# A change to a kernel

A Trainium2 kernel in Tile. Each change is traced through the code before it is run; then its result is given, and at the end why.

## The inputs

From the reference program:

~~~python
D_MODEL = 1024
BATCH = 1
SEQ = 256
DEPTH = 1
HEAD_DIM = 64
MIX_WIDTH = D_MODEL
RWKV_WIDTH = MIX_WIDTH // 2
MOBA_WIDTH = MIX_WIDTH - RWKV_WIDTH
RWKV_HEADS = RWKV_WIDTH // HEAD_DIM
MOBA_HEADS = MOBA_WIDTH // HEAD_DIM
DECAY_LORA = max(32, int(round(1.8 * D_MODEL ** 0.5 / 32)) * 32)
AAA_LORA = max(32, int(round(1.8 * D_MODEL ** 0.5 / 32)) * 32)
GATE_LORA = max(32, int(round(0.6 * D_MODEL ** 0.8 / 32)) * 32)
RWKV_LN_EPS = 64e-5
RWKV_PROJ = 3 * RWKV_WIDTH + DECAY_LORA + AAA_LORA + GATE_LORA
MOBA_PROJ = 3 * MOBA_WIDTH
IN_COLS = RWKV_PROJ + MOBA_PROJ
MOBA_BLOCK = 256
MOBA_TOPK = 3
MOBA_QUERY_CHUNK = 16
N_EXPERTS = 32
TOP_K = 4
D_FF = D_MODEL
SWIGLU_LIMIT = 7.0
SWIGLU_ALPHA = 1.702
EXPERT_ROWS = 128
NORM_EPS = 1e-6
kernel_name = 'hybrid_rwkv7_moba_moe_adaln_block'
~~~

The reference program's inputs, by name, type and shape:

~~~text
x: float32 [1, 256, 1024]
c: float32 [1, 1024]
w_ada: float32 [1, 1024, 6144]
b_ada: float32 [1, 6144]
norm1_g: float32 [1, 1024]
w_in: float32 [1, 1024, 3360]
rwkv_mu: float32 [1, 1824]
rwkv_w0: float32 [1, 512]
rwkv_w_up: float32 [1, 64, 512]
rwkv_a0: float32 [1, 512]
rwkv_a_up: float32 [1, 64, 512]
rwkv_g_up: float32 [1, 160, 512]
rwkv_k_k: float32 [1, 512]
rwkv_k_a: float32 [1, 512]
rwkv_r_k: float32 [1, 8, 64]
rwkv_ln_g: float32 [1, 512]
rwkv_ln_b: float32 [1, 512]
q_norm_g: float32 [1, 64]
k_norm_g: float32 [1, 64]
w_out: float32 [1, 1024, 1024]
norm2_g: float32 [1, 1024]
w_router: float32 [1, 1024, 32]
b_router: float32 [1, 32]
w_gate_up: float32 [1, 32, 1024, 2048]
b_gate_up: float32 [1, 32, 2048]
w_down: float32 [1, 32, 1024, 1024]
b_down: float32 [1, 32, 1024]
~~~

## The kernel

This version passes the check below. Parts that the changes do not touch are left out, as marked.

~~~python
import math
from contextlib import ExitStack
import numpy as np
import concourse.bass as bass
import concourse.tile as tile
from concourse import mybir
from concourse.bass import ds
import concourse._compat as _compat
def _warn_once_fixed(msg, *args, **kwargs):
    kwargs.pop("level", None)
_compat.warn_once_per_call_stack = _warn_once_fixed
_compat.log.warn_once_per_call_stack = _warn_once_fixed
bass.log.warn_once_per_call_stack = _warn_once_fixed
F32 = mybir.dt.float32
I32 = mybir.dt.int32
AF = mybir.ActivationFunctionType
ALU = mybir.AluOpType
AX = mybir.AxisListType
PSUM = bass.MemoryType.PSUM
D = 1024
T = 256
KC = 8
NE = 32
SL = 64
DECAY = math.exp(-0.5)
NORM_EPS = 1e-6
LN_EPS = 64e-5
_CST = {}
def _consts():
    cols = []
    def put(name, a):
        a = np.asarray(a, np.float32)
        _CST[name] = (sum(x.shape[1] for x in cols), a.shape[1])
        cols.append(a)
    p = np.arange(128)
    s = p % 64
    j = np.arange(64)
    put("ident", np.eye(128))
    put("tri", (p[:, None] < p[None, :]))
    put("iota", np.broadcast_to(j[None, :], (128, 64)))
    put("ones", np.ones((128, 1)))
    strict = (s[:, None] < j[None, :]).astype(np.float32)
    incl = (s[:, None] <= j[None, :]).astype(np.float32)
    lo = (p < 64)[:, None]
    put("mgb", np.where(lo, np.hstack([strict, incl]), np.hstack([incl, strict])))
    put("mkg", np.where(lo, np.hstack([incl, strict]), np.hstack([strict, incl])))
    for l in range(1, 6):
        b = 2 ** l
        m = (s[:, None] // (2 * b) == j[None, :] // (2 * b)) & ((s // b) % 2 == 1)[:, None] & ((j // b) % 2 == 0)[None, :]
        put(f"lev{l}", -m.astype(np.float32))
    put("lev0", -((s[:, None] % 2 == 1) & (j[None, :] == s[:, None] - 1)).astype(np.float32))
    put("id64", (s[:, None] == j[None, :]))
    k = np.arange(256)
    d2 = (k[None, :] - 128 - p[:, None]).astype(np.float32)
    d1 = (np.arange(128)[None, :] - p[:, None]).astype(np.float32)
    dd = np.hstack([d2, d1])
    put("dist", np.where(dd > 0, np.float32(-1e30), dd))
    put("reset", np.broadcast_to((k % 64 != 0)[None, :], (128, 256)))
    put("blk", (p[:, None] // 64 == p[None, :] // 64))
    put("blk2", (p[:, None] // 64 == np.arange(2)[None, :]))
    return np.ascontiguousarray(np.hstack(cols))
_CONST = _consts()
NKEEP = 128 + 128 + 64 + 1
NU = 22
_ROWS = {}
_n = 0
for _name, _r in (("c", 8), ("norm1_g", 8), ("norm2_g", 8), ("rwkv_mu", 15), ("rwkv_w0", 4), ("rwkv_a0", 4),
                  ("rwkv_k_k", 4), ("rwkv_k_a", 4), ("rwkv_r_k", 4), ("q_norm_g", 1), ("k_norm_g", 1)):
    _ROWS[_name] = (_n, _r)
    _n += _r
NROW = _n
def body(ctx, tc, cst, x, c, w_ada, b_ada, norm1_g, w_in, rwkv_mu, rwkv_w0, rwkv_w_up, rwkv_a0, rwkv_a_up, rwkv_g_up,
         rwkv_k_k, rwkv_k_a, rwkv_r_k, rwkv_ln_g, rwkv_ln_b, q_norm_g, k_norm_g, w_out, norm2_g, w_router, b_router,
         w_gate_up, b_gate_up, w_down, b_down, out, dbg=None, stop=99):
    nc = tc.nc
    mm = nc.tensor.matmul
    tr = nc.tensor.transpose
    act = nc.scalar.activation
    V = nc.vector
    G = nc.gpsimd
    cp = ctx.enter_context(tc.tile_pool(name="cp", bufs=1))
    up = ctx.enter_context(tc.tile_pool(name="up", bufs=NU))
    sm = ctx.enter_context(tc.tile_pool(name="sm", bufs=2))
    pp = ctx.enter_context(tc.tile_pool(name="pp", bufs=1, space=PSUM))
    def U(name):
        return up.tile([128, 2048], F32, name=name, tag="u")
    def S2(name, dims=None):
        t = sm.tile([128, 512], F32, name=name, tag="s2", bufs=8)
        return t
    def PA(name):
        return pp.tile([128, 2, 512], F32, name=name, tag="A", bufs=2)
    def PB(name):
        return pp.tile([128, 512], F32, name=name, tag="B", bufs=4)
    def dump(name, t):
        if dbg is not None and name in dbg:
            nc.gpsimd.dma_start(out=dbg[name], in_=t)
    def dram(ap, offset, dims):
        return bass.AP(tensor=ap.tensor, offset=ap.offset + offset, ap=dims)
    X = U("X").rearrange("p (t d) -> p t d", t=2)
    for t in range(2):
        nc.sync.dma_start(out=X[:, t, :], in_=x[0, t * 128:(t + 1) * 128, :])
    CK = cp.tile([128, NKEEP], F32, name="cst_k")
    CH = U("cst_h")
    pack = cp.tile([128, 128], F32, name="pack")
    V.memset(pack, 0.0)
    nc.scalar.dma_start(out=CK, in_=cst[:, 0:NKEEP])
    nc.scalar.dma_start(out=CH[:, 0:cst.shape[1] - NKEEP], in_=cst[:, NKEEP:])
    for name, ap in (("c", c), ("norm1_g", norm1_g), ("norm2_g", norm2_g), ("rwkv_mu", rwkv_mu), ("rwkv_w0", rwkv_w0),
                     ("rwkv_a0", rwkv_a0), ("rwkv_k_k", rwkv_k_k), ("rwkv_k_a", rwkv_k_a), ("rwkv_r_k", rwkv_r_k)):
        r0, n = _ROWS[name]
        size = int(np.prod(ap.shape))
        full = size // 128
        nc.scalar.dma_start(out=pack[r0:r0 + full, :], in_=dram(ap, 0, [[128, full], [1, 128]]))
        if size % 128:
            nc.scalar.dma_start(out=pack[r0 + full:r0 + full + 1, 0:size % 128],
                                in_=dram(ap, full * 128, [[128, 1], [1, size % 128]]))
    for name, ap in (("q_norm_g", q_norm_g), ("k_norm_g", k_norm_g)):
        nc.scalar.dma_start(out=pack[_ROWS[name][0]:_ROWS[name][0] + 1, :].rearrange("p (a b) -> p a b", a=2),
                            in_=dram(ap, 0, [[64, 1], [0, 2], [1, 64]]))
    def cc(name, lo=0, n=None):
        o, w = _CST[name]
        b = o + lo
        e = o + (w if n is None else lo + n)
        return CK[:, b:e] if o < NKEEP else CH[:, b - NKEEP:e - NKEEP]
    ident = cc("ident")
    ones = cc("ones")
    plan = []
    def q(name, fills):
        plan.append((name, fills))
    def ada(g, k):
        return lambda t: nc.sync.dma_start(out=t, in_=w_ada[0, k * 128:(k + 1) * 128, g * 2048:(g + 1) * 2048])
    for k in range(KC):
        q(("ada", 0, k), ada(0, k))
    def win(c0, w):
        def f(t):
            nc.sync.dma_start(out=t.rearrange("p (k n) -> p k n", k=KC)[:, :, 0:w],
                              in_=w_in[0, :, c0:c0 + w].rearrange("(k p) n -> p k n", p=128))
        return f
    def winm(c0, h):
        def f(t):
            nc.sync.dma_start(out=t.rearrange("p (k n) -> p k n", k=4),
                              in_=w_in[0, h * 512:(h + 1) * 512, c0:c0 + 512].rearrange("(k p) n -> p k n", p=128))
        return f
    for name, c0 in (("lo", 1536), ("k0", 512), ("k1", 768), ("r0", 0), ("r1", 256), ("v0", 1024), ("v1", 1280)):
        q(("win", name), win(c0, 256))
    for i, name in enumerate("qkv"):
        for h in range(2):
            q(("winm", name, h), winm(1824 + 512 * i, h))
    for g in (1, 2):
        for k in range(KC):
            q(("ada", g, k), ada(g, k))
    def wom(i):
        return lambda t: nc.sync.dma_start(out=t.rearrange("p (k n) -> p k n", k=2),
                                           in_=w_out[0, 512 + 256 * i:768 + 256 * i, :].rearrange("(k p) n -> p k n", p=128))
    def wor(i):
        def f(t):
            for half in range(2):
                hh = 1 - half
                nc.sync.dma_start(
                    out=t[:, half * 1024:(half + 1) * 1024],
                    in_=dram(w_out, (4 * i + hh) * 64 * D, [[128 * D, 2], [D, 64], [1, D]]))
        return f
    for i in range(2):
        q(("wo", "m", i), wom(i))
    for i in range(2):
        q(("wo", "r", i), wor(i))
    def gu(e, k):
        return lambda t: nc.sync.dma_start(out=t, in_=w_gate_up[0, e, k * 128:(k + 1) * 128, :])
    def dn(e, i):
        return lambda t: nc.sync.dma_start(out=t.rearrange("p (k n) -> p k n", k=2),
                                           in_=w_down[0, e, i * 256:(i + 1) * 256, :].rearrange("(k p) n -> p k n", p=128))
    for e in range(NE):
        for k in range(KC):
            q(("gu", e, k), gu(e, k))
        if e:
            for i in range(4):
                q(("dn", e - 1, i), dn(e - 1, i))
    for i in range(4):
        q(("dn", NE - 1, i), dn(NE - 1, i))
    S = {"next": 0, "head": 2, "peak": 2}
    W = {}
    def load_next():
        name, f = plan[S["next"]]
        t = U("w_" + "_".join(str(z) for z in name))
        f(t)
        W[name] = t
        S["next"] += 1
    def pump():
        while S["next"] < len(plan) and len(W) + max(S["head"], S["peak"]) < NU:
            load_next()
    def done(name):
        W.pop(name)
        pump()
    def need(name):
        while name not in W:
            assert len(W) + S["head"] < NU, ("no slot", name)
            load_next()
        return W[name]
    def take(name):
        S["head"] += 1
        assert len(W) + S["head"] <= NU, (name, S, list(W))
        return U(name)
    def drop(n=1, peak=None):
        S["head"] -= n
        if peak is not None:
            S["peak"] = peak
        pump()
    S["peak"] = 16
    pump()
    wm = take("wm")
# ... lines 211 to 215 left out
    nc.scalar.dma_start(out=wg[0:32, 1, :], in_=rwkv_g_up[0, 128:160, :])
    wx = wm[:, 1536:1792].rearrange("p (k n) -> p k n", k=KC)
    nc.scalar.dma_start(out=wx, in_=w_in[0, :, 1792:1824].rearrange("(k p) n -> p k n", p=128))
    lor = take("lor")
# ... lines 220 to 228 left out
    wr = cp.tile([128, KC, NE], F32, name="wr")
    nc.scalar.dma_start(out=wr, in_=w_router[0].rearrange("(k p) n -> p k n", p=128))
    br = cp.tile([128, NE], F32, name="br")
    nc.scalar.dma_start(out=br, in_=dram(b_router, 0, [[0, 128], [1, NE]]))
    bgu = cp.tile([128, 512], F32, name="bgu")
    for i in range(4):
        nc.scalar.dma_start(out=bgu[32 * i:32 * i + 32, :], in_=b_gate_up[0, :, i * 512:(i + 1) * 512])
    pk = PB("pk")
    tr(pk[:, 0:128], pack, ident)
    par = cp.tile([128, 128], F32, name="par")
    V.tensor_copy(par, pk[:, 0:128])
    def pr(name, i=0):
        return par[:, _ROWS[name][0] + i:_ROWS[name][0] + i + 1]
    def prs(name):
        r0, n = _ROWS[name]
        return par[:, r0:r0 + n]
    sc = cp.tile([128, KC], F32, name="sc")
    act(sc, prs("c"), AF.Sigmoid)
    V.tensor_tensor(out=sc, in0=sc, in1=prs("c"), op=ALU.mult)
    omu = cp.tile([128, 15], F32, name="omu")
    V.tensor_scalar(omu, prs("rwkv_mu"), -1.0, 1.0, op0=ALU.mult, op1=ALU.add)
    oka = cp.tile([128, 4], F32, name="oka")
    V.tensor_scalar(oka, prs("rwkv_k_a"), -1.0, 1.0, op0=ALU.mult, op1=ALU.add)
    qg = cp.tile([128, 1], F32, name="qg")
    V.tensor_scalar(qg, pr("q_norm_g"), 0.125, None, op0=ALU.mult)
    mhalf = cp.tile([128, 1], F32, name="mhalf")
    V.memset(mhalf, -0.5)
    def mods(g):
        a = take(f"acc{g}")
        G.memset(a, 0.0)
        nc.scalar.dma_start(out=a[0:1, :], in_=b_ada[0:1, g * 2048:(g + 1) * 2048])
        for k in range(KC):
            w = need(("ada", g, k))
            V.scalar_tensor_tensor(a, w, sc[:, k:k + 1], a, op0=ALU.mult, op1=ALU.add)
            done(("ada", g, k))
        return a
    def columns(a, lo, n, name):
        ps = PB("pcol")
        for i in range(n):
            mm(ps[:, i:i + 1], a[:, lo + i * 128:lo + (i + 1) * 128], ones, start=True, stop=True)
        r = cp.tile([128, n], F32, name=name)
        V.tensor_copy(r, ps[:, 0:n])
        return r
    def rms(t, src, dst):
        ss = sm.tile([128, 2], F32, name="rss")
        act(dst, src, AF.Square, accum_out=ss[:, 0:1])
        V.tensor_scalar(ss[:, 0:1], ss[:, 0:1], 1.0 / D, NORM_EPS, op0=ALU.mult, op1=ALU.add)
        G.tensor_tensor(out=ss[:, 1:2], in0=ss[:, 0:1], in1=mhalf, op=ALU.pow)
        V.tensor_scalar(dst, src, ss[:, 1:2], None, op0=ALU.mult)
    hT = take("hT").rearrange("p (k t) -> p k t", k=KC)
    xn = take("xn").rearrange("p (t d) -> p t d", t=2)
    for t in range(2):
# ... lines 281 to 296 left out
    A1 = cp.tile([128, KC], F32, name="A1")
# ... lines 298 to 305 left out
    def project(dst, lhs, mcol, rows=128, ps=None):
        ps = PB("pj")
        for k in range(KC):
            mm(ps[0:rows, 0:256], lhs(k), hT[:, k, :], start=(k == 0), stop=(k == KC - 1))
        sh = shifts[nsh[0] % 2]
        nsh[0] += 1
        act(sh[0:rows, 1:257], ps[0:rows, 0:256], AF.Copy, scale=pr("rwkv_mu", mcol)[0:rows])
        V.scalar_tensor_tensor(dst, ps[0:rows, 0:256], omu[0:rows, mcol:mcol + 1], sh[0:rows, 0:256], op0=ALU.mult, op1=ALU.add)
    def wv(name):
        return need(("win", name)).rearrange("p (k n) -> p k n", k=KC)
    KR = take("kr").rearrange("p (a b t) -> p a b t", a=2, b=4)
    kraw, r = KR[:, 0], KR[:, 1]
    VS = take("vs").rearrange("p (a b t) -> p a b t", a=2, b=4)
    v, sg = VS[:, 0], VS[:, 1]
    AB = take("ab").rearrange("p (a b t) -> p a b t", a=2, b=4)
# ... lines 321 to 333 left out
        ps = PA("pz")
# ... lines 335 to 344 left out
    CE = take("ce").rearrange("p (a b t) -> p a b t", a=2, b=4)
    cs, En = CE[:, 0], CE[:, 1]
    EB = take("eb").rearrange("p (a b t) -> p a b t", a=2, b=4)
# ... lines 348 to 351 left out
    lbias = cp.tile([128, 1], F32, name="lbias")
    V.memset(lbias, 8.0 * math.log(2.0))
    for i in range(2):
        ps = PB("pn")
# ... lines 356 to 358 left out
        act(o, o, AF.Ln, scale=65536.0)
    for i in range(2):
        o = rn[:, 2 * i:2 * i + 2, :]
        act(o, o, AF.Exp, scale=-0.5, bias=lbias)
# ... lines 363 to 381 left out
    BK = take("bk").rearrange("p (b c a n) -> p b c a n", a=2, b=4, c=4)
    hs = [slice(0, 64), slice(64, 128)]
    KRG = [take(f"krg{h}").rearrange("p (b c n) -> p b c n", b=4, c=4) for h in range(2)]
# ... lines 385 to 392 left out
    V.tensor_tensor(out=kp, in0=kp, in1=kraw, op=ALU.mult)
    V.tensor_tensor(out=aa, in0=aa, in1=kk, op=ALU.mult)
# ... lines 395 to 409 left out
    drk = cp.tile([128, 4, 2], F32, name="drk")
    for p in range(4):
        V.tensor_scalar(drk[:, p, :], cc("blk2"), pr("rwkv_r_k", p), None, op0=ALU.mult)
    dec = cp.tile([128, 4, 4], F32, name="dec")
# ... lines 414 to 418 left out
    bon = cp.tile([128, 4, 4], F32, name="bon")
    ps = PB("pbon")
# ... lines 421 to 428 left out
    BV = take("bv").rearrange("p (a c b n) -> p a c b n", a=2, c=4, b=4)
    bv, ysb = BV[:, 0], BV[:, 1]
    for i in range(2):
        ps = PB("pvt")
# ... lines 433 to 448 left out
    XZ = take("xz").rearrange("p (a n) -> p a n", a=2)
    Xi = XZ[:, 0, :].rearrange("p (b g c n) -> p b g c n", b=4, g=2, c=2)
    Zi = XZ[:, 1, :].rearrange("p (h b n) -> p h b n", h=2, b=8)
    YT = take("yt").rearrange("p (a n) -> p a n", a=2)
    Yi = YT[:, 0, :].rearrange("p (b g h n) -> p b g h n", b=4, g=2, h=2)
    TT = YT[:, 1, :].rearrange("p (b c n) -> p b c n", b=4, c=4)
    GB = take("gb").rearrange("p (b c n) -> p b c n", b=4, c=4)
    SB = take("sb").rearrange("p (b c h n) -> p b c h n", b=4, c=4, h=2)
    for i in range(4):
        ps = PB("pg")
# ... lines 459 to 461 left out
        V.tensor_tensor(out=GB[:, i], in0=ps.rearrange("p (c n) -> p c n", c=4), in1=cc("mgb")[:, None, :].to_broadcast([128, 4, 128]), op=ALU.mult)
    for i in range(2):
        ps = PB("pa0")
# ... lines 465 to 469 left out
        V.tensor_tensor(out=xv, in0=ps.rearrange("p (c n) -> p c n", c=8), in1=cc("lev0")[:, None, :].to_broadcast([128, 8, 64]), op=ALU.mult)
        V.tensor_tensor(out=xv, in0=xv, in1=cc("id64")[:, None, :].to_broadcast([128, 8, 64]), op=ALU.add)
    for i in range(4):
        ps = PB("pg")
# ... lines 474 to 481 left out
        ps = PB("psb")
# ... lines 483 to 486 left out
    def flip():
        for i in range(2):
            ps = PB("pyt")
            for j in range(4):
                p, g = 2 * i + j // 2, j % 2
                tr(ps[:, j * 128:(j + 1) * 128], Xi[:, p, g, :, :].rearrange("p c n -> p (c n)"), ident)
            act(Yi[:, 2 * i:2 * i + 2].rearrange("p b g h n -> p (b g h n)"), ps, AF.Copy)
# ... lines 494 to 520 left out
        ps = PB("ptt")
# ... lines 522 to 539 left out
    for c_ in range(4):
# ... lines 541 to 556 left out
        if c_ < 3:
            pst = PB("pst")
            for p in range(4):
                for hh in range(2):
                    mm(pst[hs[hh], p * 64:p * 64 + 64], SB[:, p, c_, hh, :], RS2[:, p, c_, hh, :], start=True, stop=True)
            for hh in range(2):
                pv = pst[hs[hh], 0:256].rearrange("p (b n) -> p b n", b=4)
                o = RS1[hs[hh], :, c_ + 1, hh, :]
                V.tensor_tensor(out=o, in0=pv, in1=RS1[hs[hh], :, c_, hh, :], op=ALU.add)
                V.tensor_tensor(out=o, in0=o, in1=dec[hs[hh], c_, :, None].to_broadcast([64, 4, 64]), op=ALU.mult)
        for p in range(4):
            for hh in range(2):
                mm(psw[hs[1 - hh], hh, p * 64:p * 64 + 64], GB[hs[hh], p, c_, ro[hh]:ro[hh] + 64], RS2[hs[hh], p, c_, hh, :], start=False, stop=True, skip_group_check=True)
        y = ysb[:, c_]
        act(y[64:128], psw[64:128, 0, 0:256].rearrange("p (b n) -> p b n", b=4), AF.Copy)
        V.tensor_copy(y[0:64], psw[0:64, 1, 0:256].rearrange("p (b n) -> p b n", b=4))
        st = sm.tile([128, 3, 4], F32, name="gst")
        ysq = S2("ysq")[:, 0:256].rearrange("p (b n) -> p b n", b=4)
        V.tensor_reduce(out=st[:, 0, :], in_=y, axis=AX.X, op=ALU.add)
        V.scalar_tensor_tensor(y, st[:, 0, :, None].to_broadcast([128, 4, 64]), -1.0 / 64, y, op0=ALU.mult, op1=ALU.add)
        act(ysq, y, AF.Square)
        V.tensor_reduce(out=st[:, 1, :], in_=ysq, axis=AX.X, op=ALU.add)
        V.tensor_scalar(st[:, 1, :], st[:, 1, :], 1.0 / 64, LN_EPS, op0=ALU.mult, op1=ALU.add)
        G.tensor_tensor(out=st[:, 2, :], in0=st[:, 1, :], in1=mhalf.to_broadcast([128, 4]), op=ALU.pow)
        V.tensor_tensor(out=y, in0=y, in1=st[:, 2, :, None].to_broadcast([128, 4, 64]), op=ALU.mult)
        V.tensor_tensor(out=y, in0=y, in1=lng, op=ALU.mult)
        V.tensor_tensor(out=y, in0=y, in1=bv[:, c_], op=ALU.add)
        ps = PB("pyo")
        for b_ in range(2):
            tr(ps[:, b_ * 128:(b_ + 1) * 128], y[:, 2 * b_:2 * b_ + 2, :].rearrange("p b n -> p (b n)"), ident)
        tok = slice(c_ * 64, c_ * 64 + 64)
        V.tensor_tensor(out=yT[:, :, :, tok], in0=ps[:, 0:256].rearrange("p (b h t) -> p b h t", b=2, h=2), in1=gT[:, :, :, tok], op=ALU.mult)
    dump("yT", yT)
    drop(10, peak=9)
    if stop <= 1:
        return
    QK = take("qk").rearrange("p (a t n) -> p a t n", a=2, t=2)
    MV = take("mv").rearrange("p (a t n) -> p a t n", a=2, t=2)
    vt, msq = MV[:, 0], MV[:, 1]
    QKT = take("qkt").rearrange("p (a b t) -> p a b t", a=2, b=4)
    mst = cp.tile([128, 2, 2, 8], F32, name="mst")
    for i, name in enumerate("qkv"):
        ps = [PB("pm0"), PB("pm1")]
        for k in range(KC):
            w = need(("winm", name, k // 4)).rearrange("p (k n) -> p k n", k=4)
            for t in range(2):
                mm(ps[t], hT[:, k, t * 128:(t + 1) * 128], w[:, k % 4, :], start=(k == 0), stop=(k == KC - 1))
            if k % 4 == 3:
                done(("winm", name, k // 4))
        for t in range(2):
            if i == 2:
                act(vt[:, t, :], ps[t], AF.Copy)
            else:
                act(QK[:, i, t, :], ps[t], AF.Copy)
                act(msq[:, t, :], ps[t], AF.Square)
                V.tensor_reduce(out=mst[:, t, i, :], in_=msq[:, t, :].rearrange("p (h n) -> p h n", h=8), axis=AX.X, op=ALU.add)
                V.tensor_scalar(mst[:, t, i, :], mst[:, t, i, :], 1.0 / 64, NORM_EPS, op0=ALU.mult, op1=ALU.add)
                G.tensor_tensor(out=mst[:, t, i, :], in0=mst[:, t, i, :], in1=mhalf.to_broadcast([128, 8]), op=ALU.pow)
                qv = QK[:, i, t, :].rearrange("p (h n) -> p h n", h=8)
                V.tensor_tensor(out=qv, in0=qv, in1=mst[:, t, i, :, None].to_broadcast([128, 8, 64]), op=ALU.mult)
                pt = PB("pqt")
                for p in range(4):
                    tr(pt[:, p * 128:(p + 1) * 128], QK[:, i, t, p * 128:(p + 1) * 128], ident)
                act(QKT[:, i, :, t * 128:(t + 1) * 128], pt.rearrange("p (b t) -> p b t", b=4), AF.Copy,
                    scale=(qg if i == 0 else pr("k_norm_g")))
    drop(2)
    ym = take("ym").rearrange("p (a b t) -> p a b t", a=2, b=4)[:, 0]
    for p in range(4):
        ps = PA("ps")
        for hh in range(2):
            h = hs[hh]
            mm(ps[:, hh, 0:256], QKT[h, 0, p, 128:256], QKT[h, 1, p, :], start=True, stop=True)
            mm(ps[:, hh, 256:384], QKT[h, 0, p, 0:128], QKT[h, 1, p, 0:128], start=True, stop=True)
        po = PB("po")
        for hh in range(2):
            hd = 2 * p + hh
            pb = S2("prob")
            sm_ = sm.tile([128, 6], F32, name="smx")
            V.scalar_tensor_tensor(pb[:, 0:384], cc("dist"), 2.0 ** -(hd + 1), ps[:, hh, 0:384], op0=ALU.mult, op1=ALU.add)
            for qc, sl_ in enumerate((slice(256, 384), slice(0, 256))):
                V.tensor_reduce(out=sm_[:, qc:qc + 1], in_=pb[:, sl_], axis=AX.X, op=ALU.max)
            V.tensor_scalar(sm_[:, 0:2], sm_[:, 0:2], -1.0, None, op0=ALU.mult)
            for qc, sl_ in enumerate((slice(256, 384), slice(0, 256))):
                act(pb[:, sl_], pb[:, sl_], AF.Exp, bias=sm_[:, qc:qc + 1], accum_out=sm_[:, 2 + qc:3 + qc])
            V.reciprocal(sm_[:, 4:6], sm_[:, 2:4])
            for qc, sl_ in enumerate((slice(256, 384), slice(0, 256))):
                V.tensor_scalar(pb[:, sl_], pb[:, sl_], sm_[:, 4 + qc:5 + qc], None, op0=ALU.mult)
            pt = PB("ppt")
            tr(pt[:, 0:128], pb[:, 256:384], ident)
            tr(pt[:, 128:256], pb[:, 0:128], ident)
            tr(pt[:, 256:384], pb[:, 128:256], ident)
            PT = S2("PT")
            act(PT[:, 0:384], pt[:, 0:384], AF.Copy)
            mm(po[hs[hh], 0:256], vt[:, 0, hd * 64:(hd + 1) * 64], PT[:, 0:256], start=True, stop=False, skip_group_check=True)
            mm(po[hs[hh], 128:256], vt[:, 1, hd * 64:(hd + 1) * 64], PT[:, 256:384], start=False, stop=True, skip_group_check=True)
        V.tensor_copy(ym[:, p, :], po[:, 0:256])
    dump("ym", ym)
    drop(3)
    if stop <= 2:
        return
    a1 = mods(1)
    s2 = columns(a1, 1024, 8, "s2")
    GA = take("ga").rearrange("p (a n) -> p a n", a=2)
    for n in range(2):
        ps = PB("pg1")
        mm(ps, ones.to_broadcast([128, 128]), a1[:, n * 512:(n + 1) * 512], start=True, stop=True)
        act(GA[:, 0, n * 512:(n + 1) * 512], ps, AF.Copy)
    drop(1)
    a2 = mods(2)
    c2 = columns(a2, 0, 8, "c2")
    A2 = cp.tile([128, KC], F32, name="A2")
    V.scalar_tensor_tensor(A2, c2, 1.0, prs("norm2_g"), op0=ALU.add, op1=ALU.mult)
    for n in range(2):
        ps = PB("pg1")
        mm(ps, ones.to_broadcast([128, 128]), a2[:, 1024 + n * 512:1024 + (n + 1) * 512], start=True, stop=True)
        act(GA[:, 1, n * 512:(n + 1) * 512], ps, AF.Copy)
    drop(1)
    g1, g2 = GA[:, 0], GA[:, 1]
    bd = take("bd")[0:32, 0:1024]
    nc.scalar.dma_start(out=bd, in_=b_down[0])
    g2z = cp.tile([128, 512], F32, name="g2z")
    V.tensor_copy(g2z[0:64], g2[0:64, 0:512])
    V.tensor_copy(g2z[64:128], g2[64:128, 512:1024])
    V.tensor_tensor(out=bd, in0=bd, in1=g2[0:32, :], op=ALU.mult)
    def wout(kind, t, lhs):
        for n in range(2):
            ps = PB("pwo")
            for i in range(4):
                w = need(("wo", kind, i // 2)).rearrange("p (k n) -> p k n", k=2)
                mm(ps, lhs(i, t), w[:, i % 2, n * 512:(n + 1) * 512], start=(i == 0), stop=(i == 3))
            ot = S2("ot")
            V.tensor_tensor(out=ot, in0=ps, in1=g1[:, n * 512:(n + 1) * 512], op=ALU.mult)
            xs = X[:, t, n * 512:(n + 1) * 512]
            G.tensor_tensor(out=xs, in0=xs, in1=ot, op=ALU.add)
    for t in range(2):
        wout("m", t, lambda i, t: ym[:, i, t * 128:(t + 1) * 128])
    for i in range(2):
        done(("wo", "m", i))
    for t in range(2):
        wout("r", t, lambda i, t: yT[:, i // 2, i % 2, t * 128:(t + 1) * 128])
    for i in range(2):
        done(("wo", "r", i))
    dump("x1", X)
    drop(2, peak=6)
    xn2 = take("xn2").rearrange("p (t d) -> p t d", t=2)
    h2 = take("h2").rearrange("p (k t) -> p k t", k=KC)
    for t in range(2):
        rms(t, X[:, t, :], xn2[:, t, :])
        for h in range(2):
            ps = PB("pxt2")
            for i in range(4):
                k = h * 4 + i
                tr(ps[:, i * 128:(i + 1) * 128], xn2[:, t, k * 128:(k + 1) * 128], ident)
            for i in range(4):
                k = h * 4 + i
                o = h2[:, k, t * 128:(t + 1) * 128]
                if i % 2:
                    act(o, ps[:, i * 128:(i + 1) * 128], AF.Identity, scale=A2[:, k:k + 1], bias=s2[:, k:k + 1])
                else:
                    V.tensor_scalar(o, ps[:, i * 128:(i + 1) * 128], A2[:, k:k + 1], s2[:, k:k + 1], op0=ALU.mult, op1=ALU.add)
    rt = cp.tile([128, 2, 6, NE], F32, name="rt")
    lg, msk, tmp, wt_, rk = (rt[:, :, i, :] for i in range(5))
    rs_ = cp.tile([128, 2, 16], F32, name="rs_")
    for t in range(2):
        ps = PB("plg")
        for k in range(KC):
            mm(ps[:, 0:NE], h2[:, k, t * 128:(t + 1) * 128], wr[:, k, :], start=(k == 0), stop=(k == KC - 1))
        V.tensor_tensor(out=lg[:, t, :], in0=ps[:, 0:NE], in1=br, op=ALU.add)
        v8 = rs_[:, t, 0:8]
        V.max(out=v8, in_=lg[:, t, :])
        V.tensor_scalar(msk[:, t, :], lg[:, t, :], v8[:, 3:4], None, op0=ALU.is_gt)
        V.tensor_reduce(out=rs_[:, t, 8:9], in_=msk[:, t, :], axis=AX.X, op=ALU.add)
        V.tensor_scalar(rs_[:, t, 9:10], rs_[:, t, 8:9], -1.0, 4.5, op0=ALU.mult, op1=ALU.add)
        V.tensor_scalar(tmp[:, t, :], lg[:, t, :], v8[:, 3:4], None, op0=ALU.is_equal)
        V.tensor_tensor_scan(wt_[:, t, :], ones.to_broadcast([128, NE]), tmp[:, t, :], 0.0, op0=ALU.mult, op1=ALU.add)
        V.tensor_scalar(wt_[:, t, :], wt_[:, t, :], rs_[:, t, 9:10], None, op0=ALU.is_lt)
        V.tensor_tensor(out=tmp[:, t, :], in0=tmp[:, t, :], in1=wt_[:, t, :], op=ALU.mult)
        V.tensor_tensor(out=msk[:, t, :], in0=msk[:, t, :], in1=tmp[:, t, :], op=ALU.add)
        V.tensor_scalar(rs_[:, t, 10:11], v8[:, 0:1], -1.0, None, op0=ALU.mult)
        act(wt_[:, t, :], lg[:, t, :], AF.Exp, bias=rs_[:, t, 10:11])
        V.scalar_tensor_tensor(wt_[:, t, :], wt_[:, t, :], 1.0, msk[:, t, :], op0=ALU.mult, op1=ALU.mult, accum_out=rs_[:, t, 11:12])
        V.reciprocal(rs_[:, t, 12:13], rs_[:, t, 11:12])
        V.tensor_scalar(wt_[:, t, :], wt_[:, t, :], rs_[:, t, 12:13], None, op0=ALU.mult)
        ps = PB("prk")
        if t:
            mm(ps[:, 0:NE], ones.to_broadcast([128, 128]), msk[:, 0, :], start=True, stop=False)
        mm(ps[:, 0:NE], cc("tri"), msk[:, t, :], start=(t == 0), stop=True)
        V.tensor_scalar(rk[:, t, :], ps[:, 0:NE], 1000.0, None, op0=ALU.add)
        V.tensor_tensor(out=rk[:, t, :], in0=rk[:, t, :], in1=msk[:, t, :], op=ALU.mult)
        V.tensor_scalar(rk[:, t, :], rk[:, t, :], -1000.0, None, op0=ALU.add)
        ps = PB("pwt")
        tr(ps[0:NE, 0:128], wt_[:, t, :], ident)
        wT = S2("wT")[0:NE, 0:128]
        V.tensor_copy(wT, ps[0:NE, 0:128])
        for n in range(2):
            ps = PB("pbd")
            mm(ps, wT, bd[:, n * 512:(n + 1) * 512], start=True, stop=True)
            xs = X[:, t, n * 512:(n + 1) * 512]
            V.tensor_tensor(out=xs, in0=ps, in1=xs, op=ALU.add)
    dump("lg", lg)
    dump("wt", wt_)
    dump("rk", rk)
    drop(3, peak=4)
    def gather(es, off, xg_):
        n = len(es)
        oh = S2("oh").rearrange("p (t n) -> p t n", t=2)
        for t in range(2):
            for i, e in enumerate(es):
                V.tensor_scalar(oh[:, t, i * SL:(i + 1) * SL], cc("iota"), float(off), rk[:, t, e:e + 1], op0=ALU.add, op1=ALU.is_equal)
        for k in range(KC):
            ps = PB("pga")
            for t in range(2):
                mm(ps[:, 0:n * SL], xn2[:, t, k * 128:(k + 1) * 128], oh[:, t, 0:n * SL], start=(t == 0), stop=(t == 1))
            if k % 2:
                act(xg_[:, k, 0:n * SL], ps[:, 0:n * SL], AF.Identity, scale=A2[:, k:k + 1], bias=s2[:, k:k + 1])
            else:
                V.tensor_scalar(xg_[:, k, 0:n * SL], ps[:, 0:n * SL], A2[:, k:k + 1], s2[:, k:k + 1], op0=ALU.mult, op1=ALU.add)
    def spread(e, off, ct):
        ps = PB("pct")
        for t in range(2):
            ow = S2("ow")[:, 0:2 * SL].rearrange("p (a n) -> p a n", a=2)
            V.tensor_scalar(ow, cc("iota")[:, None, :].to_broadcast([128, 2, SL]), float(off), rk[:, t, e:e + 1], op0=ALU.add, op1=ALU.is_equal)
            V.tensor_scalar(ow, ow, wt_[:, t, e:e + 1], None, op0=ALU.mult)
            tr(ps[:, t * 128:(t + 1) * 128], ow.rearrange("p a n -> p (a n)"), ident)
        V.tensor_copy(ct, ps[:, 0:256])
    def gate_up(e, xl):
        ps = PA("pgu")
        for a in range(2):
            for h in range(2):
                o = (2 * a + h) * 32 + e
                mm(ps[hs[h], a, :], ident[:, o:o + 1].to_broadcast([128, SL]), bgu, start=True, stop=False, skip_group_check=True)
        for k in range(KC):
            w = need(("gu", e, k))
            for a in range(2):
                for h in range(2):
                    mm(ps[hs[h], a, :], xl(k), w[:, a * 1024 + h * 512:a * 1024 + (h + 1) * 512], start=False, stop=(k == KC - 1), skip_group_check=True)
            done(("gu", e, k))
        gt = S2("gt")
        ut = S2("ut")
        V.tensor_scalar(gt, ps[:, 0, :], 7.0, None, op0=ALU.min)
        V.tensor_scalar(ut, ps[:, 1, :], 7.0, -7.0, op0=ALU.min, op1=ALU.max)
        act(gt, gt, AF.Silu, scale=1.702)
        V.scalar_tensor_tensor(ut, ut, 1.0, gt, op0=ALU.add, op1=ALU.mult)
        return ut
    def down(e, ut):
        pt = PB("pat")
        for f in range(4):
            tr(pt[:, f * 128:(f + 1) * 128], ut[:, f * 128:(f + 1) * 128], ident)
        at = S2("at").rearrange("p (f h s) -> p f h s", f=4, h=2)
        act(at.rearrange("p f h s -> p (f h s)"), pt, AF.Copy, scale=1.0 / 1.702)
        pz = PB("pzd")
        for j in range(KC):
            w = need(("dn", e, j // 2)).rearrange("p (k n) -> p k n", k=2)
            for h in range(2):
                mm(pz[hs[h], :], at[:, j % 4, j // 4, :], w[:, j % 2, h * 512:(h + 1) * 512], start=(j == 0), stop=(j == KC - 1), skip_group_check=True)
            if j % 2:
                done(("dn", e, j // 2))
        z = S2("z")
        V.tensor_tensor(out=z, in0=pz, in1=g2z, op=ALU.mult)
        return z
    def combine(pairs, last=False):
        for t in range(2):
            ps = PA("pcb")
            for i, (ct, z) in enumerate(pairs):
                for h in range(2):
                    mm(ps[:, h, :], ct[hs[h], t * 128:(t + 1) * 128], z[hs[h], :], start=(i == 0), stop=(i == len(pairs) - 1))
            for h in range(2):
                xs = X[:, t, h * 512:(h + 1) * 512]
                V.tensor_tensor(out=xs, in0=ps[:, h, :], in1=xs, op=ALU.add)
                if last:
                    nc.sync.dma_start(out=out[0, t * 128:(t + 1) * 128, h * 512:(h + 1) * 512], in_=xs)
    groups = [[0], [1, 2, 3]] + [list(range(i, i + 4)) for i in range(4, NE, 4)]
    XG = {}
    def prep(g):
        t = take("xg").rearrange("p (k n) -> p k n", k=KC)
        gather(groups[g], 0, t)
        for i, e in enumerate(groups[g]):
            XG[e] = (t, i)
    prep(0)
    todo = []
    pend = None
    for e in range(NE):
        t, i = XG[e]
        ut = gate_up(e, lambda k: t[:, k, i * SL:(i + 1) * SL])
        g = [j for j, x_ in enumerate(groups) if e in x_][0]
        if e == groups[g][-1]:
            drop(1)
        if e == groups[g][0] and g + 1 < len(groups):
            prep(g + 1)
        if pend is not None:
            todo.append((pend[0], pend[1], down(pend[0], pend[2])))
        ct = sm.tile([128, 256], F32, name="ct", bufs=4)
        spread(e, 0, ct)
        if len(todo) == 2:
            combine([(a, b) for _, a, b in todo])
            todo = []
        pend = (e, ct, ut)
    todo.append((pend[0], pend[1], down(pend[0], pend[2])))
    combine([(a, b) for _, a, b in todo], last=True)
_NAMES = ['x', 'c', 'w_ada', 'b_ada', 'norm1_g', 'w_in', 'rwkv_mu', 'rwkv_w0', 'rwkv_w_up', 'rwkv_a0', 'rwkv_a_up',
          'rwkv_g_up', 'rwkv_k_k', 'rwkv_k_a', 'rwkv_r_k', 'rwkv_ln_g', 'rwkv_ln_b', 'q_norm_g', 'k_norm_g', 'w_out',
          'norm2_g', 'w_router', 'b_router', 'w_gate_up', 'b_gate_up', 'w_down', 'b_down']
def kernel(**inputs):
    import concourse.bacc as bacc
    from concourse.bass_utils import run_bass_kernel_spmd
    nc = bacc.Bacc("TRN2", target_bir_lowering=False, num_devices=1)
    arrays = {"in_cst": _CONST}
    for name in _NAMES:
        arrays["in_" + name] = np.ascontiguousarray(inputs[name])
    args = {k[3:]: nc.dram_tensor(k, a.shape, mybir.dt.from_np(a.dtype), kind="ExternalInput").ap() for k, a in arrays.items()}
    out = nc.dram_tensor("out_0", (1, T, D), F32, kind="ExternalOutput").ap()
    with tile.TileContext(nc) as tc, ExitStack() as ctx:
        body(ctx, tc, out=out, **args)
    r = run_bass_kernel_spmd(nc, [arrays], core_ids=[0])
    return r.results[0]["out_0"]
~~~

## The check

Each version is built for the chip and then run in the instruction-level simulator with its race detector on. The run must end, and the outputs must be finite and agree with the reference within bounds. A version can fail by a data race, a semaphore race, a deadlock, NaN or inf, wrong values, a read of memory that it has not written, or a refusal by the build. The simulator fills memory that was never written with NaN and refuses most reads of bytes that still belong to an earlier tile. Tile gives a tile its slot at its first write; tiles of one tag take their slots in the order in which the code first writes them, while other ready work may be reordered; a deadlock over slots is found when the kernel is built. The race detector takes semaphore waits and drains, with what follows from them, as order. Queue order serves between TensorE's matmuls and transposes, except in the row-tile case below; on another engine it does not order a compute instruction's write after an earlier compute instruction's read, whatever the distance. It also counts as data races, when nothing orders them, two engines on one PSUM bank and 32-partition quadrant, reads included; two matmuls from different row tiles of one tiling mode into one bank and quadrant; and two Pool instructions in which different Q7 cores both read or both write the same 16 partitions, the cores being counted from each operand's start partition. A wait on an engine's compute instruction covers its earlier compute instructions. Most reads of SBUF or PSUM bytes last written under another tensor's name are refused, padding included.

## Change 1, to the kernel above

~~~diff
--- before.py
+++ after.py
@@ -37,6 +37,7 @@
     j = np.arange(64)
     put("ident", np.eye(128))
     put("tri", (p[:, None] < p[None, :]))
+    put("pidx", p[:, None])
     put("iota", np.broadcast_to(j[None, :], (128, 64)))
     put("ones", np.ones((128, 1)))
     strict = (s[:, None] < j[None, :]).astype(np.float32)
@@ -60,8 +61,9 @@
     put("blk2", (p[:, None] // 64 == np.arange(2)[None, :]))
     return np.ascontiguousarray(np.hstack(cols))
 _CONST = _consts()
-NKEEP = 128 + 128 + 64 + 1
-NU = 22
+NKEEP = 128 + 128 + 64 + 1 + 1
+NU = 21
+OVER = 4
 _ROWS = {}
 _n = 0
 for _name, _r in (("c", 8), ("norm1_g", 8), ("norm2_g", 8), ("rwkv_mu", 15), ("rwkv_w0", 4), ("rwkv_a0", 4),
@@ -753,44 +755,55 @@
             mm(ps, wT, bd[:, n * 512:(n + 1) * 512], start=True, stop=True)
             xs = X[:, t, n * 512:(n + 1) * 512]
             V.tensor_tensor(out=xs, in0=ps, in1=xs, op=ALU.add)
+    flg = cp.tile([128, 1], I32, name="flg")
+    ps = PB("pcn")
+    for t in range(2):
+        mm(ps[:, 0:NE], ones.to_broadcast([128, 128]), msk[:, t, :], start=(t == 0), stop=(t == 1))
+    V.tensor_reduce(out=rs_[:, 0, 13:14], in_=ps[:, 0:NE], axis=AX.X, op=ALU.max)
+    V.tensor_scalar(rs_[:, 0, 14:15], rs_[:, 0, 13:14], SL + 0.5, None, op0=ALU.is_gt)
+    V.tensor_copy(flg, rs_[:, 0, 14:15])
     dump("lg", lg)
     dump("wt", wt_)
     dump("rk", rk)
-    drop(3, peak=4)
-    def gather(es, off, xg_):
-        n = len(es)
+    drop(3, peak=7)
+    def onehot(o, rank, off):
+        if off:
+            V.tensor_scalar(o, cc("iota"), float(off), rank, op0=ALU.add, op1=ALU.is_equal)
+        else:
+            V.tensor_scalar(o, cc("iota"), rank, None, op0=ALU.is_equal)
+    def gather(ranks, off, xg_):
+        n = len(ranks) * SL
         oh = S2("oh").rearrange("p (t n) -> p t n", t=2)
         for t in range(2):
-            for i, e in enumerate(es):
-                V.tensor_scalar(oh[:, t, i * SL:(i + 1) * SL], cc("iota"), float(off), rk[:, t, e:e + 1], op0=ALU.add, op1=ALU.is_equal)
+            for i, rank in enumerate(ranks):
+                onehot(oh[:, t, i * SL:(i + 1) * SL], rank[t], off)
         for k in range(KC):
             ps = PB("pga")
             for t in range(2):
-                mm(ps[:, 0:n * SL], xn2[:, t, k * 128:(k + 1) * 128], oh[:, t, 0:n * SL], start=(t == 0), stop=(t == 1))
+                mm(ps[:, 0:n], xn2[:, t, k * 128:(k + 1) * 128], oh[:, t, 0:n], start=(t == 0), stop=(t == 1))
             if k % 2:
-                act(xg_[:, k, 0:n * SL], ps[:, 0:n * SL], AF.Identity, scale=A2[:, k:k + 1], bias=s2[:, k:k + 1])
+                act(xg_[:, k, 0:n], ps[:, 0:n], AF.Identity, scale=A2[:, k:k + 1], bias=s2[:, k:k + 1])
             else:
-                V.tensor_scalar(xg_[:, k, 0:n * SL], ps[:, 0:n * SL], A2[:, k:k + 1], s2[:, k:k + 1], op0=ALU.mult, op1=ALU.add)
-    def spread(e, off, ct):
+                V.tensor_scalar(xg_[:, k, 0:n], ps[:, 0:n], A2[:, k:k + 1], s2[:, k:k + 1], op0=ALU.mult, op1=ALU.add)
+    def spread(rank, weight, off, ct):
         ps = PB("pct")
         for t in range(2):
-            ow = S2("ow")[:, 0:2 * SL].rearrange("p (a n) -> p a n", a=2)
-            V.tensor_scalar(ow, cc("iota")[:, None, :].to_broadcast([128, 2, SL]), float(off), rk[:, t, e:e + 1], op0=ALU.add, op1=ALU.is_equal)
-            V.tensor_scalar(ow, ow, wt_[:, t, e:e + 1], None, op0=ALU.mult)
-            tr(ps[:, t * 128:(t + 1) * 128], ow.rearrange("p a n -> p (a n)"), ident)
+            ow = S2("ow")
+            onehot(ow[:, 0:SL], rank[t], off)
+            V.tensor_scalar(ow[:, 128:256].rearrange("p (a n) -> p a n", a=2), ow[:, None, 0:SL].to_broadcast([128, 2, SL]), weight[t], None, op0=ALU.mult)
+            tr(ps[:, t * 128:(t + 1) * 128], ow[:, 128:256], ident)
         V.tensor_copy(ct, ps[:, 0:256])
-    def gate_up(e, xl):
+    def gate_up(sel, xl, wk, free):
         ps = PA("pgu")
         for a in range(2):
             for h in range(2):
-                o = (2 * a + h) * 32 + e
-                mm(ps[hs[h], a, :], ident[:, o:o + 1].to_broadcast([128, SL]), bgu, start=True, stop=False, skip_group_check=True)
+                mm(ps[hs[h], a, :], sel(2 * a + h), bgu, start=True, stop=False, skip_group_check=True)
         for k in range(KC):
-            w = need(("gu", e, k))
+            w = wk(k)
             for a in range(2):
                 for h in range(2):
                     mm(ps[hs[h], a, :], xl(k), w[:, a * 1024 + h * 512:a * 1024 + (h + 1) * 512], start=False, stop=(k == KC - 1), skip_group_check=True)
-            done(("gu", e, k))
+            free(k)
         gt = S2("gt")
         ut = S2("ut")
         V.tensor_scalar(gt, ps[:, 0, :], 7.0, None, op0=ALU.min)
@@ -798,7 +811,7 @@
         act(gt, gt, AF.Silu, scale=1.702)
         V.scalar_tensor_tensor(ut, ut, 1.0, gt, op0=ALU.add, op1=ALU.mult)
         return ut
-    def down(e, ut):
+    def down(ut, wk, free):
         pt = PB("pat")
         for f in range(4):
             tr(pt[:, f * 128:(f + 1) * 128], ut[:, f * 128:(f + 1) * 128], ident)
@@ -806,11 +819,10 @@
         act(at.rearrange("p f h s -> p (f h s)"), pt, AF.Copy, scale=1.0 / 1.702)
         pz = PB("pzd")
         for j in range(KC):
-            w = need(("dn", e, j // 2)).rearrange("p (k n) -> p k n", k=2)
+            w = wk(j)
             for h in range(2):
-                mm(pz[hs[h], :], at[:, j % 4, j // 4, :], w[:, j % 2, h * 512:(h + 1) * 512], start=(j == 0), stop=(j == KC - 1), skip_group_check=True)
-            if j % 2:
-                done(("dn", e, j // 2))
+                mm(pz[hs[h], :], at[:, j % 4, j // 4, :], w[:, h * 512:(h + 1) * 512], start=(j == 0), stop=(j == KC - 1), skip_group_check=True)
+            free(j)
         z = S2("z")
         V.tensor_tensor(out=z, in0=pz, in1=g2z, op=ALU.mult)
         return z
@@ -825,34 +837,85 @@
                 V.tensor_tensor(out=xs, in0=ps[:, h, :], in1=xs, op=ALU.add)
                 if last:
                     nc.sync.dma_start(out=out[0, t * 128:(t + 1) * 128, h * 512:(h + 1) * 512], in_=xs)
+    def overflow():
+        xg_ = take("ovx").rearrange("p (k n) -> p k n", k=KC)
+        wt2 = [take("ovw0"), take("ovw1")]
+        ov = cp.tile([128, 48], F32, name="ov")
+        ct = cp.tile([128, 256], F32, name="ovct")
+        flag = nc.values_load(flg[0:1, 0:1], min_val=0, max_val=1)
+        with tc.If(flag > 0):
+            cnt = ov[:, 0:1]
+            V.memset(cnt, 0.0)
+            with tc.For_i(0, NE, 1) as e:
+                rank = [ov[:, 1 + t:2 + t] for t in range(2)]
+                weight = [ov[:, 3 + t:4 + t] for t in range(2)]
+                eq = ov[:, 8:40]
+                V.tensor_scalar(eq, cc("iota")[:, 0:NE], cnt, None, op0=ALU.is_equal)
+                for t in range(2):
+                    junk = S2("junk")
+                    V.scalar_tensor_tensor(junk[:, 0:NE], rk[:, t, :], 1.0, eq, op0=ALU.mult, op1=ALU.mult, accum_out=rank[t])
+                    V.scalar_tensor_tensor(junk[:, NE:2 * NE], wt_[:, t, :], 1.0, eq, op0=ALU.mult, op1=ALU.mult, accum_out=weight[t])
+                bs = S2("bs").rearrange("p (i n) -> p i n", i=4)
+                for i in range(4):
+                    V.tensor_scalar(ov[:, 40:41], cnt, float(32 * i), None, op0=ALU.add)
+                    V.tensor_scalar(bs[:, i, 0:1], cc("pidx"), ov[:, 40:41], None, op0=ALU.is_equal)
+                for off in range(SL, T, SL):
+                    gather([rank], off, xg_)
+                    spread(rank, weight, off, ct)
+                    def wk(k):
+                        w = wt2[k % 2]
+                        nc.sync.dma_start(out=w, in_=w_gate_up[0, ds(e, 1), k * 128:(k + 1) * 128, :].rearrange("a p n -> (a p) n"))
+                        return w
+                    def wd(j):
+                        w = wt2[(j // 2) % 2].rearrange("p (k n) -> p k n", k=2)
+                        if j % 2 == 0:
+                            nc.sync.dma_start(out=w, in_=w_down[0, ds(e, 1), j * 128:(j + 2) * 128, :].rearrange("a (k p) n -> p (a k) n", p=128))
+                        return w[:, j % 2]
+                    ut = gate_up(lambda i: bs[:, i, 0:1].to_broadcast([128, SL]), lambda k: xg_[:, k, 0:SL], wk, lambda k: None)
+                    combine([(ct, down(ut, wd, lambda j: None))])
+                V.tensor_scalar(cnt, cnt, 1.0, None, op0=ALU.add)
+        drop(3, peak=4)
     groups = [[0], [1, 2, 3]] + [list(range(i, i + 4)) for i in range(4, NE, 4)]
     XG = {}
+    def ranks(e):
+        return [rk[:, t, e:e + 1] for t in range(2)]
     def prep(g):
         t = take("xg").rearrange("p (k n) -> p k n", k=KC)
-        gather(groups[g], 0, t)
+        gather([ranks(e) for e in groups[g]], 0, t)
         for i, e in enumerate(groups[g]):
-            XG[e] = (t, i)
+            XG[e] = (t, i, g)
+    def run_down(e, ct, ut):
+        def wd(j):
+            return need(("dn", e, j // 2)).rearrange("p (k n) -> p k n", k=2)[:, j % 2]
+        def free(j):
+            if j % 2:
+                done(("dn", e, j // 2))
+        return ct, down(ut, wd, free)
     prep(0)
     todo = []
     pend = None
     for e in range(NE):
-        t, i = XG[e]
-        ut = gate_up(e, lambda k: t[:, k, i * SL:(i + 1) * SL])
-        g = [j for j, x_ in enumerate(groups) if e in x_][0]
+        t, i, g = XG[e]
+        def sel(b):
+            o = b * 32 + e
+            return ident[:, o:o + 1].to_broadcast([128, SL])
+        ut = gate_up(sel, lambda k: t[:, k, i * SL:(i + 1) * SL], lambda k: need(("gu", e, k)), lambda k: done(("gu", e, k)))
         if e == groups[g][-1]:
             drop(1)
         if e == groups[g][0] and g + 1 < len(groups):
             prep(g + 1)
         if pend is not None:
-            todo.append((pend[0], pend[1], down(pend[0], pend[2])))
+            todo.append(run_down(*pend))
         ct = sm.tile([128, 256], F32, name="ct", bufs=4)
-        spread(e, 0, ct)
+        spread(ranks(e), [wt_[:, t_, e:e + 1] for t_ in range(2)], 0, ct)
         if len(todo) == 2:
-            combine([(a, b) for _, a, b in todo])
+            combine(todo)
             todo = []
         pend = (e, ct, ut)
-    todo.append((pend[0], pend[1], down(pend[0], pend[2])))
-    combine([(a, b) for _, a, b in todo], last=True)
+        if e == OVER:
+            overflow()
+    todo.append(run_down(*pend))
+    combine(todo, last=True)
 _NAMES = ['x', 'c', 'w_ada', 'b_ada', 'norm1_g', 'w_in', 'rwkv_mu', 'rwkv_w0', 'rwkv_w_up', 'rwkv_a0', 'rwkv_a_up',
           'rwkv_g_up', 'rwkv_k_k', 'rwkv_k_a', 'rwkv_r_k', 'rwkv_ln_g', 'rwkv_ln_b', 'q_norm_g', 'k_norm_g', 'w_out',
           'norm2_g', 'w_router', 'b_router', 'w_gate_up', 'b_gate_up', 'w_down', 'b_down']
~~~

### Trace

1. Hunks in order.
- `pidx` constant: one new column in `CK`; ident 0, tri 128, pidx 256, iota 257, ones 321.
- `NKEEP` 322, `NU` 22 to 21 (tag "u" slots), `OVER = 4`.
- `flg` (I32, `cp`), PSUM "pcn" (tag B), `rs_[:, 0, 13:15]`; peak 4 becomes 7.
- `onehot`, `gather`, `spread` take rank and weight operands; `ow` (tag s2) uses columns 0:64 and 128:256.
- `gate_up`, `down` take callbacks for weights and selector.
- `overflow`: three "u" tiles `ovx`, `ovw0`, `ovw1`; `ov`, `ovct` in `cp`; `values_load`, `tc.If`, `tc.For_i`, DMAs with `ds(e, 1)`.
- Main loop: `run_down`, `sel`, `overflow()` after e == 4.

2. Constants. `cc` picks `CK` when `o < NKEEP`. ones sits at 321, width 1, ending at 322; mgb starts at 322 and reads `CH[:, 0:128]`. `CH` gets the same columns as before. `CK` lives in `cp`, so iota and pidx stay valid in the expert phase. Closed.

3. `NU = 21` against the head counter. Can `len(W) + S["head"] <= NU` fail early? `pump` fills W to `NU - max(head, peak)`: with peak 16 it was 6 and is now 5. The bound `len(W) + peak <= NU` moves with NU. `need` loads past that only while `len(W) + head < NU`. The takes and drops of the RWKV phase are partly in lines left out. The printed design keeps head at or under peak, so no printed line trips the assert.

4. Head count in the expert phase. After `drop(3)` in attention the kept tiles are X, CH and three more that `drop(2, peak=6)` and `drop(3)` later release. Peak 6 covers xn2 and h2, and the old peak 4 covers two `xg` tiles: head is 2 (X, xn2) after the router. prep(0): 3. e=0: drop to 2, prep(1): 3. e=1: prep(2): 4. e=3: drop to 3. e=4: prep(3): 4. `overflow` takes three: 7, equal to peak 7. W holds at most 21 − 7 = 14, total 21. The assert in `take` holds with equality.

5. The flag. "pcn" sums `msk` over both token halves with a ones matrix, start at t=0, stop at t=1; `msk` was written for both t. `rs_` has 16 columns, and 13 and 14 were unused. `is_gt 64.5` then a copy to I32 gives 0 or 1. The passing version handles only ranks 0 to 63 and agrees with the reference, so no expert exceeds 64 tokens by an amount that matters; the flag is expected to be 0 and the body skipped at run time. The body is still built and scheduled.

6. `onehot` with off 0: `iota == rank`, the same as iota + 0. In `spread`, columns 0:64 of `ow` are written, then read broadcast into 128:256, disjoint ranges, and the transpose reads 128:256, all written. Non-selected ranks are −1000 and match nothing. Same values as before.

7. `down`: `wd(j)` returns `[:, j % 2]` of the k=2 view, 1024 columns, and `w[:, h*512:(h+1)*512]` equals the old index. `free(j)` releases on odd j. `sel` and the lambdas over `e`, `t`, `i` are called inside the same trip. `todo` now holds (ct, z) pairs as `combine` expects. Sound.

8. Tag "u" slots at the `If`. Live: X, xn2, xg of group 2, xg of group 3, 14 weight tiles, all written before the block in code order: 18. `ovx`, `ovw0`, `ovw1` are first written inside the block: 21 of 21. Earlier weight tiles have all their readers before the block. It fits exactly. After the block the three are dropped and W may grow to 17, with head 4: 21 again.

9. Tag "s2", 8 slots. What is live across the block? Trips of `todo`: e=1 appends z0; e=2 appends z1, combine, empty; e=3 appends z2; e=4 appends z3, combine, empty. So at `overflow` only `pend`'s `ut` of expert 4 is live, read at e=5: 1 slot held, 7 left. Inside one loop trip the allocations are junk 2, bs 1, and per off: oh, ow 2, gt, ut, at, z = 7, three times, 24 in all. `bs` is read by `gate_up` in every off and is held throughout. Run by hand: junk0, junk1 are written and never read, free after their writes; bs holds 1; oh frees after the gather matmuls; ow after each transpose; gt after `ut` is formed; ut after the transposes; at after the matmuls; z after combine. At most ut4, bs and a few short tiles need slots together, well under 8. No cycle over slots shows in this order.

10. PSUM. Tag A (2 slots) and B (4) have no tile live across the block: "pgu" of e=4 is drained into gt and ut, "pcb" into X. Inside, each tile is read before later ones need its slot. `combine` with one pair writes row tile h into bank h of "pcb", so the two row tiles use different banks.

11. Values in the body, should it run. `cnt` is set to 0 by memset and raised by 1 at the end of each trip; `eq` picks column e; the accumulations give rank and weight. `bs[:, i, 0:1]` is 1 at partition 32i+e, matching `ident` column `b*32+e`; trip 31 reaches partition 127. off = 64, 128, 192 cover ranks 64 to 255. `wk` alternates two tiles; `wd` loads rows j*128 to (j+2)*128, j=6 ending at 1024. `ov[:, 40:41]` is rewritten four times on VectorE between reads, a pattern Tile tracks. Only `xg_[:, k, 0:64]` is written and read. `ovct` is written fully before use.

12. Tiles made outside the `If` but first written inside it: `ovx`, `ovw0`, `ovw1`, `ov`, `ovct`. A tile gets its slot at its first write, here within a conditional block that is scheduled as a unit, and the "u" slots it takes were used by earlier tiles and are reused by weight loads after the block. None of these five is read after the block, so a skipped body leaves no read of unwritten bytes. How the builder hands such a slot in and out of a conditional loop, the Trainium skill does not say. The same holds for `values_load` and register-indexed DMAs, legal in form on the sync queue with matching dtypes.

13. Space. One "u" slot fewer frees 8 KiB per partition; the additions are about 1.2 KiB in `cp`. SBUF use falls.

14. Weighing. The rewritten main path computes the same values (steps 6, 7), the counts close exactly at 21 (steps 4, 8), and s2 and PSUM slots suffice (steps 9, 10). No printed line produces a fault. The riskiest new access is the first write of `ovx`, `ovw0`, `ovw1` inside `tc.If`, which needs all three remaining slots; `drop(3, peak=7)` is the line that reserves them. The remaining risk is a refusal or slot deadlock at build around the conditional loop, which the printed lines cannot settle. A pass is forecast, with moderate confidence.

Verdict before the run: it passes the check (chance of passing: 55 in 100).

### Result

The version deadlocked.

~~~text
DeadlockException: Deadlock detected!
Tile junk_2828 (needed by I-2813, BassTileConditionalBlock from kernel.py::846) is waiting for a slot of tag 's2' of pool 'sm' (bufs=8); only 1 of that tag's slots is held (by ut_2688), but this control-flow block can't start until as many are free as its body uses.
If the tiles on a line above must be live at the same time, raise bufs= for their tag or give some of them another tag.
  line 931, in kernel: with tile.TileContext(nc) as tc, ExitStack() as ctx:
~~~

## Trying a fix

The message says that the conditional block cannot start until tag 's2' has as many of its 8 slots free as the body uses, and that ut_2688 holds one. The body makes many more than eight "s2" tiles per trip (junk, bs, then oh, ow, gt, ut, at, z per offset), so it claims all eight. ut_2688 fits expert 4's `ut`: `pend = (e, ct, ut)` keeps it for `run_down(*pend)` in trip 5, after the block. Holder and block wait on each other. `if e == OVER:` with `overflow()` sets this off, and any other trip would too, since each ends with its own `ut` pending. A repair must start the block with no "s2" tile live. Calling it before `prep(0)` does that without more space; raising bufs may only let the body claim more.

~~~diff
--- before.py
+++ after.py
@@ -64,5 +64,4 @@
 NKEEP = 128 + 128 + 64 + 1 + 1
 NU = 21
-OVER = 4
 _ROWS = {}
 _n = 0
@@ -892,4 +891,5 @@
                 done(("dn", e, j // 2))
         return ct, down(ut, wd, free)
+    overflow()
     prep(0)
     todo = []
@@ -913,6 +913,4 @@
             todo = []
         pend = (e, ct, ut)
-        if e == OVER:
-            overflow()
     todo.append(run_down(*pend))
     combine(todo, last=True)
~~~

Before `prep(0)` every "s2" and PSUM tile has had its last reader, so all eight slots can be free. For tag "u", peak 6 allows 15 weight tiles; with X, xn2 and the three overflow tiles that makes 20 of 21. Afterwards `drop(3, peak=4)` restores the old budget, and X only gets its additions in another order. The remaining risk is a fault in the conditional loop, such as its register loads or slot hand-over, that the deadlock hid. Chance of passing: 77 in 100.

The patched version passed the check.

The run confirms that the block's place was the fault. Whether the body ran is not shown, and no chip run was made. The patch cures the fault for the check. It gives up `OVER` and the place after expert 4, where other experts' work was in flight. "A repair must start the block with no "s2" tile live" is too strong: a separate tag for the body's tiles would also remove that claim on "s2", given space.

## Why change 1 failed

The rule comes from the message: a control-flow block cannot start until as many slots of a tag are free as its body uses. The body's exact demand is not printed; with one of eight slots held, it exceeds seven. Before the change `ut` was carried across trips too, but no block existed, and straight-line code takes slots one tile at a time. The build stops whatever `flg` would hold.

On a chip. The build stops while the instructions are being ordered, so no program exists and nothing reaches a chip.

The trace in hindsight. Step 9 went wrong. Its counts hold: one slot held by `ut` of expert 4, seven left, 24 allocations in the body. It then closed with "At most ut4, bs and a few short tiles need slots together, well under 8." That assumed a conditional block can start with only as many slots free as its tiles need together.

Step 12 called the block "scheduled as a unit" and left slot handling around it open, but applied this only to the five tiles made outside the `If`. Step 14 repeated the error in "s2 and PSUM slots suffice" and ranked the "u" tiles as the riskiest access.

Step 10 argues about the inside of the block in the same way, but its first sentence, that no PSUM tile is live across the block, holds. Step 8 sets the body's three "u" tiles against three free slots. The message faults neither step's tags, and the patched version starts the block at another point, so those counts at expert 4 were not run.

Step 4 has a smaller slip, without effect on the result. It lists "X, CH and three more" as kept after attention's `drop(3)`. From there to `drop(3, peak=7)` the printed takes and drops lower the head by one, to the step's own 2, so three tiles were kept, not five: `X`, and the tiles of `yT` and `ym`, which `wout` still reads. Its later counts hold.

To carry over. When a change puts pool allocations inside `tc.If` or `tc.For_i`, compare for each tag the tiles the body uses, up to all of `bufs`, with `bufs` minus the tiles written before the block, not used in it and read after it. The peak of live tiles inside the body is not the number to test for the block's start.
